# # MLP up-projection evacuation: ReLU moved to the vector engine, squaring moved to the scalar engine

A Trainium2 kernel in raw Bass, reviewed for correctness before it was run.

## The reference

~~~python
import math
import jax, jax.numpy as jnp
from jax import lax
import numpy as np
D_MODEL = 1024
BATCH = 1
SEQ = 1024
DEPTH = 2
DEC_BATCH = 1
DEC_SEQ = 32
PAST_LEN = 128
CHUNK = 64
N_META = 16
HEAD_DIM = 64
N_HEADS = 8
N_KV_HEADS = 2
N_GROUPS = N_HEADS // N_KV_HEADS
IDX_HEADS = 4
IDX_DIM = 64
ROT_DIM = HEAD_DIM // 4
ROPE_THETA = 500000.0
CONV_DIM = D_MODEL // 2
CONV_WIDTH = 3
D_FF = 4 * D_MODEL
TOPK_MAX = 256
Q_BLOCK = 128
EPS = 1e-6
Q_COLS = N_HEADS * HEAD_DIM
KV_COLS = N_KV_HEADS * HEAD_DIM
END_Q = Q_COLS
END_K = END_Q + KV_COLS
END_V = END_K + KV_COLS
END_IQ = END_V + IDX_HEADS * IDX_DIM
END_IK = END_IQ + IDX_DIM
END_IW = END_IK + IDX_HEADS
END_CB = END_IW + CONV_DIM
END_CC = END_CB + CONV_DIM
END_CX = END_CC + CONV_DIM
END_GA = END_CX + D_MODEL
D_IN = END_GA + D_MODEL
kernel_name = "hybrid_dsa_shortconv_stream_step"
def rms_norm(x, g):
    xf = x.astype(jnp.float32)
    y = xf * lax.rsqrt(jnp.mean(xf * xf, axis=-1, keepdims=True) + EPS)
    return (y * g.astype(jnp.float32)).astype(x.dtype)
def rope(x, pos):
    half = ROT_DIM // 2
    inv = jnp.exp(-math.log(ROPE_THETA) * jnp.arange(half, dtype=jnp.float32) * (2.0 / ROT_DIM))
    ang = pos.astype(jnp.float32)[:, None] * inv[None, :]
    cos = jnp.cos(ang)[None, :, None, :]
    sin = jnp.sin(ang)[None, :, None, :]
    xr = x[..., :ROT_DIM].astype(jnp.float32)
    x1, x2 = xr[..., :half], xr[..., half:]
    rot = jnp.concatenate([x1 * cos - x2 * sin, x2 * cos + x1 * sin], axis=-1).astype(x.dtype)
    return jnp.concatenate([rot, x[..., ROT_DIM:]], axis=-1)
def dsa_attend(q, qi, wi, q_chunk, k, v, ki, key_chunk, topk):
    f32 = jnp.float32
    s = jnp.einsum('bqhd,bld->bqhl', qi.astype(f32), ki.astype(f32)) * (IDX_DIM ** -0.5)
    score = jnp.einsum('bqh,bqhl->bql', wi.astype(f32), jax.nn.relu(s))
    adm = key_chunk[None, :] <= q_chunk[:, None]
    score = jnp.where(adm[None], score, -jnp.inf)
    _, idx = lax.top_k(score, topk)
    valid = key_chunk[idx] <= q_chunk[None, :, None]
    kg = jax.vmap(lambda kb, ib: kb[ib])(k, idx)
    vg = jax.vmap(lambda vb, ib: vb[ib])(v, idx)
    logits = jnp.einsum('bqhgd,bqkhd->bqhgk', q.astype(f32), kg.astype(f32)) * (HEAD_DIM ** -0.5)
    logits = jnp.where(valid[:, :, None, None, :], logits, -jnp.inf)
    p = jax.nn.softmax(logits, axis=-1)
    o = jnp.einsum('bqhgk,bqkhd->bqhgd', p, vg.astype(f32))
    return o.astype(q.dtype)
def sparse_attention(q, qi, wi, q_chunk, k, v, ki, key_chunk, topk):
    B, L = q.shape[0], q.shape[1]
    if L <= Q_BLOCK:
        return dsa_attend(q, qi, wi, q_chunk, k, v, ki, key_chunk, topk)
    nb = -(-L // Q_BLOCK)
    pad = nb * Q_BLOCK - L
    def blocks(a):
        a = jnp.pad(a, [(0, 0), (0, pad)] + [(0, 0)] * (a.ndim - 2))
        a = a.reshape((B, nb, Q_BLOCK) + a.shape[2:])
        return jnp.moveaxis(a, 1, 0)
    qc = jnp.pad(q_chunk, (0, pad), mode='edge').reshape(nb, Q_BLOCK)
    out = lax.map(lambda xs: dsa_attend(xs[0], xs[1], xs[2], xs[3], k, v, ki, key_chunk, topk),
                  (blocks(q), blocks(qi), blocks(wi), qc))
    out = jnp.moveaxis(out, 0, 1).reshape((B, nb * Q_BLOCK) + out.shape[3:])
    return out[:, :L]
def token_mixers(h, pos, q_chunk, key_chunk, k_past, v_past, ki_past, conv_past,
                 w_in, conv_w, w_attn_out, w_conv_out, w_o, topk):
    B, L, _ = h.shape
    z = h @ w_in
    q, k, v, qi, ki, wi, cb, cc, cx, ga, gb = jnp.split(
        z, [END_Q, END_K, END_V, END_IQ, END_IK, END_IW, END_CB, END_CC, END_CX, END_GA], axis=-1)
    q = rope(q.reshape(B, L, N_HEADS, HEAD_DIM), pos).reshape(B, L, N_KV_HEADS, N_GROUPS, HEAD_DIM)
    k_new = rope(k.reshape(B, L, N_KV_HEADS, HEAD_DIM), pos)
    v_new = v.reshape(B, L, N_KV_HEADS, HEAD_DIM)
    qi = rope(qi.reshape(B, L, IDX_HEADS, IDX_DIM), pos)
    ki_new = rope(ki[:, :, None, :], pos)[:, :, 0, :]
    wi = wi * (IDX_HEADS ** -0.5)
    k_all = jnp.concatenate([k_past, k_new], axis=1)
    v_all = jnp.concatenate([v_past, v_new], axis=1)
    ki_all = jnp.concatenate([ki_past, ki_new], axis=1)
    o = sparse_attention(q, qi, wi, q_chunk, k_all, v_all, ki_all, key_chunk, topk)
    y_a = o.reshape(B, L, Q_COLS) @ w_attn_out
    u = cc * cx
    u_pad = jnp.concatenate([conv_past, u], axis=1)
    conv = sum(conv_w[j] * u_pad[:, j:j + L] for j in range(CONV_WIDTH))
    y_b = (cb * conv) @ w_conv_out
    conv_new = u_pad[:, -(CONV_WIDTH - 1):]
    m = jax.nn.sigmoid(ga) * y_a + jax.nn.sigmoid(gb) * y_b
    return m @ w_o, k_new, v_new, ki_new, conv_new
def trunk_layer(x, pos, q_chunk, key_chunk, k_past, v_past, ki_past, conv_past, gains,
                w_in, conv_w, w_attn_out, w_conv_out, w_o, w_up, w_down, topk):
    a, k_new, v_new, ki_new, conv_new = token_mixers(
        rms_norm(x, gains[0]), pos, q_chunk, key_chunk, k_past, v_past, ki_past, conv_past,
        w_in, conv_w, w_attn_out, w_conv_out, w_o, topk)
    x = x + rms_norm(a, gains[1])
    f = jnp.square(jax.nn.relu(rms_norm(x, gains[2]) @ w_up)) @ w_down
    x = x + rms_norm(f, gains[3])
    return x, k_new, v_new, ki_new, conv_new
def setup_inputs(seed: int = 0) -> dict:
    key = jax.random.key(seed)
    ks = jax.random.split(key, 16)
    f32 = jnp.float32
    def nrm(k, shape, scale):
        return jax.random.normal(k, shape, f32) * scale
    return {
        "x_prompt": nrm(ks[0], (BATCH, SEQ, D_MODEL), 1.0),
        "x_sample": nrm(ks[1], (DEC_BATCH, DEC_SEQ, D_MODEL), 1.0),
        "cache_k": nrm(ks[2], (DEPTH, DEC_BATCH, PAST_LEN, N_KV_HEADS, HEAD_DIM), 1.0),
        "cache_v": nrm(ks[3], (DEPTH, DEC_BATCH, PAST_LEN, N_KV_HEADS, HEAD_DIM), 1.0),
        "cache_kidx": nrm(ks[4], (DEPTH, DEC_BATCH, PAST_LEN, IDX_DIM), 1.0),
        "state_conv": nrm(ks[5], (DEPTH, DEC_BATCH, CONV_WIDTH - 1, CONV_DIM), 1.0),
        "meta_tokens": nrm(ks[6], (N_META, D_MODEL), 1.0),
        "norm_gains": 1.0 + nrm(ks[7], (DEPTH, 4, D_MODEL), 0.05),
        "w_in": nrm(ks[8], (DEPTH, D_MODEL, D_IN), D_MODEL ** -0.5),
        "conv_w": nrm(ks[9], (DEPTH, CONV_WIDTH, CONV_DIM), CONV_WIDTH ** -0.5),
        "w_attn_out": nrm(ks[10], (DEPTH, Q_COLS, D_MODEL), Q_COLS ** -0.5),
        "w_conv_out": nrm(ks[11], (DEPTH, CONV_DIM, D_MODEL), CONV_DIM ** -0.5),
        "w_o": nrm(ks[12], (DEPTH, D_MODEL, D_MODEL), D_MODEL ** -0.5),
        "w_up": nrm(ks[13], (DEPTH, D_MODEL, D_FF), D_MODEL ** -0.5),
        "w_down": nrm(ks[14], (DEPTH, D_FF, D_MODEL), D_FF ** -0.5),
    }
def reference(x_prompt, x_sample, cache_k, cache_v, cache_kidx, state_conv, meta_tokens,
              norm_gains, w_in, conv_w, w_attn_out, w_conv_out, w_o, w_up, w_down):
    B = x_prompt.shape[0]
    xp = jnp.concatenate(
        [jnp.broadcast_to(meta_tokens[None].astype(x_prompt.dtype), (B, N_META, D_MODEL)), x_prompt], axis=1)
    T = xp.shape[1]
    pos_p = jnp.arange(T, dtype=jnp.int32)
    chunk_p = jnp.where(pos_p < N_META, -1, (pos_p - N_META) // CHUNK)
    topk_p = min(TOPK_MAX, x_prompt.shape[1] // 4)
    k_empty = jnp.zeros((B, 0, N_KV_HEADS, HEAD_DIM), xp.dtype)
    ki_empty = jnp.zeros((B, 0, IDX_DIM), xp.dtype)
    conv_zero = jnp.zeros((B, CONV_WIDTH - 1, CONV_DIM), xp.dtype)
    xs = x_sample
    S = xs.shape[1]
    P = cache_k.shape[2]
    pos_s = P + jnp.arange(S, dtype=jnp.int32)
    qchunk_s = jnp.ones((S,), jnp.int32)
    kchunk_s = jnp.concatenate([jnp.zeros((P,), jnp.int32), jnp.ones((S,), jnp.int32)])
    topk_s = min(TOPK_MAX, (P + S) // 4)
    kp, vp, kip, cp = [], [], [], []
    ksl, vsl, kisl, csl = [], [], [], []
    for l in range(DEPTH):
        xp, k_n, v_n, ki_n, c_n = trunk_layer(
            xp, pos_p, chunk_p, chunk_p, k_empty, k_empty, ki_empty, conv_zero, norm_gains[l],
            w_in[l], conv_w[l], w_attn_out[l], w_conv_out[l], w_o[l], w_up[l], w_down[l], topk_p)
        kp.append(k_n); vp.append(v_n); kip.append(ki_n); cp.append(c_n)
        xs, k_n, v_n, ki_n, c_n = trunk_layer(
            xs, pos_s, qchunk_s, kchunk_s, cache_k[l], cache_v[l], cache_kidx[l], state_conv[l], norm_gains[l],
            w_in[l], conv_w[l], w_attn_out[l], w_conv_out[l], w_o[l], w_up[l], w_down[l], topk_s)
        ksl.append(k_n); vsl.append(v_n); kisl.append(ki_n); csl.append(c_n)
    y_prompt = xp[:, N_META:]
    y_sample = xs
    return (y_prompt, y_sample,
            jnp.stack(kp), jnp.stack(vp), jnp.stack(kip), jnp.stack(cp),
            jnp.stack(ksl), jnp.stack(vsl), jnp.stack(kisl), jnp.stack(csl))
_drawn_inputs = setup_inputs
def setup_inputs(seed=0):
    import zlib
    import numpy as np
    out = dict(_drawn_inputs(seed))
    spreads = {}
    factors = {}
    for name, (base, spread) in spreads.items():
        noise = np.random.default_rng([zlib.crc32(name.encode()), seed]).standard_normal(out[name].shape)
        drawn = base * np.exp(spread * noise) if base else spread * noise
        out[name] = __import__('jax').numpy.asarray(drawn.astype(out[name].dtype))
    for name, factor in factors.items():
        out[name] = (out[name] * factor).astype(out[name].dtype)
    return out
~~~

## The kernel before

This version passed the check below.

Parts that the change does not touch are left out, as marked.

~~~python
import numpy as np
import concourse.bass as bass
from concourse import mybir
from contextlib import ExitStack
F32, F32R, U32, BF16 = mybir.dt.float32, mybir.dt.float32r, mybir.dt.uint32, mybir.dt.bfloat16
I32 = mybir.dt.int32
ALU, ACT, AX = mybir.AluOpType, mybir.ActivationFunctionType, mybir.AxisListType
P = 128
D_MODEL, SEQ, DEPTH, DEC_SEQ, PAST = 1024, 1024, 2, 32, 128
CHUNK, N_META, HD, NH, NKV, NIDX, ROT = 64, 16, 64, 8, 2, 4, 16
CONV, D_FF, TOPK_P, TOPK_S, EPS = 512, 4096, 256, 40, 1e-6
GROUP = NH // NKV
KT = D_MODEL // P
META0, NEW0 = SEQ, SEQ + N_META
NTOK = SEQ + N_META + DEC_SEQ
T, NCH = 1074, 3
CW = T // NCH
PAST0, NKEY = NTOK, NTOK + PAST
KEY0, NCOL = N_META, N_META + NKEY
SPECIAL = SEQ // P
MS = N_META + DEC_SEQ
ORDER = [SPECIAL] + list(range(SPECIAL))
ROWS = [P] * SPECIAL + [MS]
C_IK, C_K, C_V, C_IW = 768, 832, 960, 1088
QC, QG = 1092, 364
NROT = 15
NBLK = 18
NGATE, NCONV, NMERGE, NWO, NFB = 16, 12, 8, 8, 4
S_CONV, S_GATE = 0, NCONV
S_MERGE = S_GATE + NGATE
S_WO = S_MERGE + NMERGE
S_MLP = S_WO + NWO
NSLAB = S_MLP + NFB * 16
NRAW = KT + NSLAB
NDONE = NSLAB - NWO - KT
D_MLP = S_WO
EXT = [N_META + P * (i + 1) for i in range(SPECIAL)] + [MS + PAST]
RANKED = [SPECIAL] + list(range(1, SPECIAL))
SC_OFF, MB_OFF = {}, {}
# ... lines 40 to 43 left out
SC_COLS = _o
# ... lines 45 to 48 left out
MB_COLS = _o
BIG = 1e30
BITS = 31
SEARCHED = [(c, t) for c, t in enumerate(RANKED) if t not in (SPECIAL, 1)]
# ... lines 53 to 66 left out
SHIFT = [(1024 - n) // 2 if 512 < n < 640 else 0 for n in EXT]
MT_AT = (0, 32, 64)
NST = MT_AT[2] + N_META
NGRP = 9 * NKV
ROW_UNITS = [(i, g) for i in range(NGRP) for g in range(0 if EXT[ORDER[i // NKV]] <= 1024 else -1, GROUP)]
ROW_NO = {u: k for k, u in enumerate(ROW_UNITS)}
NROW = len(ROW_UNITS)
LONG = max(EXT)
PIECE = P - 8
PARTS = (0, PIECE - 1, CW - PIECE)
ITEMS = [(0, c) for c in range(NCH)] + [(j, c) for c in range(NCH) for j in range(1, KT)]
LAST = [NCH + (KT - 1) * (c + 1) - 1 for c in range(NCH)]
EVENTS = [(0, 0), (0, 1), (1, 0), (0, 2), (1, 1), (1, 2)]
SIDES = [2, 0, 1]
DOWNS = [(0, i) for i in range(NCH)] + [(j, i) for i in range(NCH) for j in range(1, KT)]
S_DOWN = S_MLP + NFB * 16 - KT
# ... lines 83 to 88 left out
CONV_STEPS = {0: (0, 0), 1: (0, 1), 4: (1, 0), 5: (1, 1), 7: (2, 0), 8: (2, 1), 11: (3, 0), 12: (3, 1)}
CONV_LOWS = {3: 0, 6: 1, 10: 2, 14: 3}
KEY_PARTS = [(META0, NTOK + PAST), (0, 2 * P), (2 * P, META0)]
# ... lines 92 to 96 left out
CONST_COLS = {"gain": DEPTH * 4 * KT, "convw": DEPTH * 3 * 4, "state": DEPTH * 4 * 2,
              "rcos": 9 * ROT, "rsin": 9 * ROT, "negk": 8, "posk": 8, "adm": EXT[SPECIAL], "ident": P}
def build(nc, d):
    ctx = ExitStack()
    with ctx:
        names = set()
        def sem(name):
            assert name not in names
            names.add(name)
            return ctx.enter_context(nc.semaphore(name))
# ... lines 107 to 121 left out
        ROW = (T * 4 + 31) // 32 * 32
# ... lines 123 to 127 left out
        X = at("X", [P, KT, T], F32, r_x)
        SC = at("SC", [P, SC_COLS], F32, r_x)
        MB = at("MB", [P, MB_COLS], BF16, r_x + SC_COLS * 4)
        r_e = r_x + SC_COLS * 4 + MB_COLS * 2 + 32
        EQ = at("EQ", [P, QC], F32, r_e)
        assert SC_COLS * 4 + MB_COLS * 2 + 32 + QC * 4 <= KT * T * 4 + 160
        GA = at("GA", [P, 2, T], F32, r_x)
        GB = at("GB", [P, 2, T], F32, r_x + 2 * ROW)
        MA = at("MA", [P, T], F32, r_x + 4 * ROW)
        MBB = at("MBB", [P, T], F32, r_x + 5 * ROW)
        MM = at("MM", [P, 2, T], F32, r_x + 6 * ROW)
# ... lines 139 to 164 left out
        AREA = [area(0, r_a, r_h), area(1, r_h, r_a)]
        PB = at("PB", [P, GROUP, LONG], F32, r_x)
# ... lines 167 to 169 left out
        V = at("V", [P, 10, NKV * HD], F32, r_q)
        IK = at("IK", [P, 2, NCOL], F32R, r_q + 10 * 256 * 4)
        SQ = at("SQ", [P, 2, T], F32, r_q)
        SS = at("SS", [P, T], F32, r_q + 2 * ROW)
        RS = at("RS", [P, T], F32, r_q + 3 * ROW)
        W = at("W", [P, 2, 2, KT, P], F32R, r_w)
        ST = at("ST", [P, NBLK, P], F32R, r_w)
        SB = at("SB", [P, QC], F32, r_w + NBLK * P * 4)
        RX = at("RX", [P, 3, QC], F32, r_w)
        assert 3 * QC * 4 <= NBLK * P * 4 + 4384
        R0 = at("R0", [P, EXT[7]], F32, r_e)
        KH = at("KH", [P, 4, P], F32R, r_w + NBLK * P * 4 + 4384)
# ... lines 182 to 184 left out
        QH = at("QH", [P, NH, P], F32R, r_m + 4160)
        PR = at("PR", [P, 3, PAST], F32, r_q + 4 * NKV * HD * 4)
        assert 4160 + 4096 <= MB_COLS * 2 and 3 * PAST <= 4 * NKV * HD
        PASS = at("PASS", [P, SC_COLS], BF16, r_q + 10 * 256 * 4)
        assert SC_COLS * 2 <= 2 * NKEY * 4
        RANK = at("RANK", [P, EXT[7]], F32, r_q + 10 * 256 * 4)
        PT = at("PT", [P, 3, 512], F32, r_q + 10 * 256 * 4)
        PTR = at("PTR", [P, 3, 512], F32R, r_q + 10 * 256 * 4)
        r_f = r_q + 10 * NKV * HD * 4
        SQE = at("SQE", [P, 2, CW], F32, r_f)
        DND = at("DND", [P, 3, PIECE], F32, r_f + 2880)
        MT = at("MT", [P, 2, GROUP, NST], F32R, r_f)
        VM = at("VM", [P, NKV * HD], F32R, r_f + 2 * GROUP * NST * 4)
# ... lines 198 to 201 left out
        RAW = own("RAW", [P, 2, QC], F32)
        IQ = own("IQ", [P, 4, P], F32R)
        RT = own("RT", [P, 2, NROT, ROT], F32)
        WI = own("WI", [P, 2, NIDX], F32)
        CST = own("CST", [P, sum(CONST_COLS.values())], F32)
# ... lines 207 to 210 left out
        SQRT = own("SQRT", [P, 1], F32)
        identr = own("identr", [P, P], F32R)
        ones = own("ones", [P, P], F32)
        MEANC = own("MEANC", [P, 3, 6], F32)
        TU = own("TU", [P, 8], U32)
        TX = own("TX", [P, 8], U32)
        TC = own("TC", [P, 8], U32)
        CNT = own("CNT", [P, 8], F32)
        NEED = own("NEED", [P, 8], F32)
        LEAST = own("LEAST", [P, 3 * GROUP], F32)
        TAIL = own("TAIL", [P, GROUP], F32)
        DEN = own("DEN", [P, 3 * GROUP], F32)
        RDEN = own("RDEN", [P, 3 * GROUP], F32)
        CO = own("CO", [P, 4, 4], F32)
        TOP = own("TOP", [P, 8], F32)
        KTH = own("KTH", [P, 2], F32)
        PS = ctx.enter_context(nc.psum_tensor("PS", [P, 8, 512], F32))
        def bank(b, n=3):
            return PS[:, b:b + n, 0:CW]
        def ch(ap):
            return ap.rearrange("p (c n) -> p c n", c=NCH)
        flat = PS[:, :, :].rearrange("p b n -> p (b n)")
# ... lines 233 to 239 left out
        raw_split = sem("raw_split")
        slab_done = sem("slab_done")
        ditem_done, ditem_drained = sem("ditem_done"), sem("ditem_drained")
        dsq_made, dsq_added, sqe_made, sqe_added = (
# ... lines 244 to 256 left out
        mt_clear, vm_made, mt_hi, mt_made = sem("mt_clear"), sem("vm_made"), sem("mt_hi"), sem("mt_made")
        qs_stored, ks_stored, meta_keys = sem("qs_stored"), sem("ks_stored"), sem("meta_keys")
        idx_done, idx_relu, idx_added = sem("idx_done"), sem("idx_relu"), sem("idx_added")
        topk_step = sem("topk_step")
        gates_drained, gates_stored = sem("gates_drained"), [sem("gates_stored0"), sem("gates_stored1")]
        cc_drained, conv_drained, conv_step = sem("cc_drained"), sem("conv_drained"), sem("conv_step")
        conv_hi, conv_lo, conv_out = sem("conv_hi"), sem("conv_lo"), sem("conv_out")
        conv_tap = sem("conv_tap")
        qs_in, ks_in = [sem("qs_in0"), sem("qs_in1"), sem("qs_in2")], [sem("ks_in%d" % i) for i in range(len(KEY_PARTS))]
        logit_done, masked, tail_masked = sem("logit_done"), sem("masked"), sem("tail_masked")
        exp_done, rden_made, p_ready = sem("exp_done"), sem("rden_made"), sem("p_ready")
        turned_p, pt_made, pv_done = sem("turned_p"), sem("pt_made"), sem("pv_done")
        o_made, o_hi, o_lo = sem("o_made"), sem("o_hi"), sem("o_lo")
        pads_zero, mask0 = sem("pads_zero"), sem("mask0")
        gate_in = [sem("gate_in0"), sem("gate_in1")]
        half_done = sem("half_done")
        item_done, item_drained = sem("item_done"), sem("item_drained")
        sqc_made, sqc_added, sqd_made, sqd_added = (
            sem("sqc_made"), sem("sqc_added"), sem("sqd_made"), sem("sqd_added"))
        sumc_done, meanc_made, stdc_done, rsc_step, dnc_made, rsc_bcast, rsc_copied = (
            sem("sumc_done"), sem("meanc_made"), sem("stdc_done"), sem("rsc_step"), sem("dnc_made"),
            sem("rsc_bcast"), sem("rsc_copied"))
        mid_scaled, x_mid, mid_stored, h2_hi = (
            sem("mid_scaled"), sem("x_mid"), sem("mid_stored"), sem("h2_hi"))
        xt_mid = sem("xt_mid")
        half_drained, merge_step, merge_drained, m_hi, m_lo = (
            sem("half_drained"), sem("merge_step"), sem("merge_drained"), sem("m_hi"), sem("m_lo"))
        up_scaled = sem("up_scaled")
        up_drained, up_sq, a_hi, a_lo = sem("up_drained"), sem("up_sq"), sem("a_hi"), sem("a_lo")
        down_drained = sem("down_drained")
        y_out = sem("y_out")
        N_TOP = {SPECIAL: TOPK_S // 8 * 2, 1: (EXT[1] - TOPK_P) // 8 * 2 + 3}
        N_TOPK = 8 + sum(N_TOP.values()) + 8 * 7 + 1 + len(SEARCHED) * (BITS + 1) + 4 + 2 * BITS
        half_h = sem("half_h")
        STEPS = [(a, kv, kt) for a in range(9) for kv in range(NKV) for kt in range(len(key_tiles(ORDER[a])))]
        NU = len(STEPS)
        def rows_at(u):
            a, kv, kt = STEPS[u]
            n = len(key_tiles(ORDER[a]))
            return [(j, g) for j, g in ROW_UNITS if j == NKV * a + kv + 2 and min(max(g, 0), n - 1) == kt]
        ENDS = [u + 1 for u, (_, _, kt) in enumerate(STEPS) if u + 1 == NU or STEPS[u + 1][2] == 0]
        def raw_q(l, k):
            return RX[:, k - 2, :] if l == 0 and 2 <= k < 5 else RAW[:, k % 2, :]
        block = ctx.enter_context(nc.Block())
        @block.sync
        def _(sp):
            sp.dma_start(X[:, 4:KT, side(0)], d["xT"][:, 4:KT, side(0)]).then_inc(x_in[0], 16)
            sp.dma_start(CST[:, :], d["consts"]).then_inc(inputs_in, 16)
            sp.wait_ge(x_in[0], 32)
            for l in range(DEPTH):
                for k in range(KT):
                    if l == 0 and k in (1, 3):
                        i = (k + 1) // 2
                        sp.dma_start(X[:, :, side(i)], d["xT"][:, :, side(i)]).then_inc(x_in[i], 16)
                    if l == 0 and 2 <= k < 5:
# ... lines 312 to 336 left out
        def _(g_):
# ... lines 338 to 345 left out
            def wq_lo(l, k):
                WQ = AREA[l][0]
# ... lines 348 to 362 left out
            for l in range(DEPTH):
# ... lines 364 to 382 left out
                def split_slabs(g0, g1, other=0):
                    with g_.Fori(g0, g1) as g:
                        for s in range(2):
                            g_.wait_ge(raw_in[s], (l * (NRAW // 2) + KT // 2 + g + 1) * 16)
                            g_.wait_ge(slab_done, l * NDONE + g * 2 + s - 1 - other)
                            split(W[:, s, 0, :, :].rearrange("p k n -> p (k n)"),
                                  W[:, s, 1, :, :].rearrange("p k n -> p (k n)"),
                                  RAW[:, s, 0:KT * P], l * NSLAB + g * 2 + s + 1)
                split_slabs(2, S_WO // 2)
                for j in range(KT + 2):
                    i = S_WO + j
                    g_.wait_ge(raw_in[i % 2], (l * (NRAW // 2) + KT // 2 + i // 2 + 1) * 16)
                    if j == 0:
                        g_.wait_ge(slab_done, l * NDONE + S_WO - 1)
                        hi, lo = W[:, 0, 0, :, :], W[:, 0, 1, :, :]
                    elif j < KT:
                        g_.wait_ge(slab_done, l * NDONE + S_WO)
                        hi, lo = WR[:, j - 1, 0, :, :], WR[:, j - 1, 1, :, :]
                    else:
                        g_.wait_ge(item_done, l * len(ITEMS) + NCH)
                        g_.wait_ge(slab_done, l * NDONE + S_WO)
                        hi, lo = W[:, j - KT, 0, :, :], W[:, j - KT, 1, :, :]
                    split(hi.rearrange("p k n -> p (k n)"), lo.rearrange("p k n -> p (k n)"),
# ... lines 406 to 419 left out
                for j in range(KT):
                    i = S_DOWN + j
                    g_.wait_ge(raw_in[i % 2], (l * (NRAW // 2) + KT // 2 + i // 2 + 1) * 16)
                    if j == 0:
                        g_.wait_ge(slab_done, (l + 1) * NDONE - 1)
                        hi, lo = W[:, 0, 0, :, :], W[:, 0, 1, :, :]
                    else:
                        g_.wait_ge(slab_done, (l + 1) * NDONE)
                        hi, lo = WD[:, j - 1, 0, :, :], WD[:, j - 1, 1, :, :]
                    split(hi.rearrange("p k n -> p (k n)"), lo.rearrange("p k n -> p (k n)"),
# ... lines 430 to 439 left out
        def _(pe):
            def slab(l, i, s, b0, act, ks=range(KT), signal=True):
                ks = list(ks)
                for k in ks:
                    last = slab_step(s, b0, act, k, k == ks[0], k == ks[-1])
                last.then_inc(slab_done if signal else half_done, 1)
            def slab_step(s, b0, act, k, first, last):
                for w, a in ((0, 0), (0, 1), (1, 0)):
# ... lines 448 to 478 left out
            def first_slabs(act, ready, drained):
                for s in range(2):
                    drained(s)
                    for k in range(KT):
                        if s == 0:
                            ready(k)
                        last = slab_step(s, 3 * s, act, k, k == 0, k == KT - 1)
                    last.then_inc(slab_done, 1)
            def slab_in(l, i):
                pe.wait_ge(raw_split, l * NRAW + KT + i + 3)
# ... lines 489 to 515 left out
            for l in range(DEPTH):
# ... lines 517 to 596 left out
                def early(i, k0, k1):
# ... lines 598 to 610 left out
                    if k1 == KT:
                        last.then_inc(slab_done, 1)
                for n in range(9):
                    pe.wait_ge(st_hi, (l * 9 + n + 1) * 3)
# ... lines 615 to 655 left out
                for s in range(2):
                    slab_in(l, S_GATE + NGATE - 2 + s)
                    pe.wait_ge(gates_drained, (l + 1) * NGATE - 1 + s)
                    for k in range(KT):
                        last = slab_step(s, 3 - 3 * s, H, k, k == 0, k == KT - 1)
                        if s and k in (4, 5):
                            last.then_inc(half_h, 1)
                    last.then_inc(slab_done, 1)
                pe.wait_ge(gates_drained, (l + 1) * NGATE + 2)
                pe.wait_ge(v_put, (l + 1) * 9)
# ... lines 666 to 797 left out
                up_item(1, 1, range(KT))
                up_item(0, 2, range(KT)).then_inc(slab_done, 1)
                up_item(1, 2, range(KT)).then_inc(slab_done, 1)
                chunk_sums(l, 5)
                def up_pair(b):
# ... lines 803 to 806 left out
                def rest_of_up(b, g0=1):
                    with pe.Fori(g0, 4) as g:
                        for s in range(2):
                            slab_in(l, S_MLP + b * 16 + g * 2 + s)
                            pe.wait_ge(up_drained, (l * NFB + b) * 8 + g * 2 + s + 1)
                            slab(l, g, s, 3 * s, H)
                def all_down(b):
                    def a_ready(k):
                        pe.wait_ge(a_hi, (l * NFB + b) * 8 + k + 1)
                        pe.wait_ge(a_lo, (l * NFB + b) * 8 + k + 3)
                    def up_banks(s):
                        slab_in(l, S_MLP + b * 16 + 8 + s)
                        pe.wait_ge(up_drained, (l * NFB + b) * 8 + 8 + s + 1)
                    first_slabs(A, a_ready, up_banks)
                    with pe.Fori(1, 4) as g:
# ... lines 822 to 825 left out
                for s in range(2):
                    slab_in(l, S_MLP + 2 + s)
                    pe.wait_ge(up_drained, l * NFB * 8 + 2 + s + 1)
                    for k in range(KT):
                        if s == 0 and k == 4:
                            chunk_broadcast(l, 5)
                        last = slab_step(s, 3 * s, H, k, k == 0, k == KT - 1)
                    last.then_inc(slab_done, 1)
                rest_of_up(0, 2)
                all_down(0)
# ... lines 836 to 841 left out
                slab_in(l, S_DOWN)
                pe.wait_ge(up_drained, (l + 1) * NFB * 8 + 1)
                for k in range(KT):
                    pe.wait_ge(a_hi, (l * NFB + NFB - 1) * 8 + k + 1)
                    pe.wait_ge(a_lo, (l * NFB + NFB - 1) * 8 + k + 3)
                    for i in range(NCH):
                        last = item(W[:, 0], i, 0, SIDES[i], A, [k], 0, KT - 1)
                        if k == KT - 1:
                            last.then_inc(ditem_done, 1)
                pe.wait_ge(up_drained, (l + 1) * NFB * 8 + 2)
                for n, (j, i) in enumerate(DOWNS):
                    if j == 0:
# ... lines 854 to 876 left out
        def _(act):
# ... lines 878 to 889 left out
            def edge_squares(l, i, js):
                for j in js:
# ... lines 892 to 896 left out
                    if n >= 2:
                        act.wait_ge(sqe_added, n - 1)
                    nc.scalar.activation(SQE[:, j % 2, :], X[:, j, side(i)], ACT.Square).then_inc(sqe_made, 1)
                    if l and j == KT - 1:
                        act.dma_start(d["x_keep"][:, :, side(i)], X[:, :, side(i)]).then_inc(edge_stored, 16)
            def h_rows(l, i, js):
                H, HN = AREA[l][12:14]
# ... lines 904 to 916 left out
            def past(l):
                act.wait_ge(a_lo, l * NFB * 8 + 2)
                act.dma_start(V[:, 9, :], d["past_v"][l:l + 1].rearrange("a p x n -> p (a x n)")).then_inc(past_in, 16)
                act.dma_start(PR[:, :, :], d["past_k"][l:l + 1].rearrange("a p x n -> p (a x) n")).then_inc(past_in, 16)
# ... lines 921 to 945 left out
            for l in range(DEPTH):
# ... lines 947 to 1002 left out
                def cc_copy(j):
                    act.wait_ge(slab_done, l * NDONE + S_CONV + 3 * j + 1)
                    if j:
                        act.wait_ge(conv_drained, l * 8 + 2 * j - 1)
                    copy(ch(CC[:, :]), bank(conv_bank(3 * j))).then_inc(cc_drained, 1)
                if l == 0:
                    copy_out(0)
# ... lines 1010 to 1023 left out
                for n, t in enumerate(ORDER):
                    m, nn = ROWS[t], l * 9 + n
                    act.wait_ge(turned, l * 27 + 3 * n + 1)
                    if n:
                        act.wait_ge(idx_done, l * 32 + 4 * max(n - 1, 1))
                    if n:
                        act.wait_ge(qs_stored, nn * 16)
# ... lines 1031 to 1070 left out
                def gate(g, s, rows):
                    act.wait_ge(slab_done, l * NDONE + S_GATE + g * 2 + s + 1)
                    act.wait_ge(gates_stored[s], (l * 8 + g + 1) * 16)
                    nc.scalar.activation(ch(GS[:, s, :]), bank(3 - 3 * s), ACT.Sigmoid)\
                        .then_inc(gates_drained, 1)
                    act.wait_ge(gates_drained, l * NGATE + g * 2 + s + 3)
# ... lines 1077 to 1163 left out
                def wo_item(n):
                    j, c = ITEMS[n]
                    act.wait_ge(item_done, l * len(ITEMS) + n + 1)
                    if l or n >= 3:
                        act.wait_ge(sqc_added, l * len(ITEMS) + n - 2)
                    nc.scalar.activation(SQC[:, n % 3, :], PS[:, n % 6, 0:CW], ACT.Square).then_inc(sqc_made, 1)
                    copy(X[:, j, c * CW:(c + 1) * CW], PS[:, n % 6, 0:CW]).then_inc(item_drained, 1)
                def kept(ap, c):
                    return ap[:, :, c * CW:(c + 1) * CW]
                def mid_load(c):
                    act.dma_start(kept(HN, c), kept(d["x_keep"] if l else d["xT"], c)).then_inc(xt_mid, 16)
                def std_c(e):
                    mean_root(mid_no(l, e), PS[0:PIECE, 6, e * 3:e * 3 + 3])
                def rs_c(e):
                    c = EVENTS[e][1]
                    act.wait_ge(rsc_bcast, mid_no(l, e) + 1)
                    copy(RS[:, c * CW:(c + 1) * CW], PS[:, 7, 0:CW]).then_inc(rsc_copied, 1)
                def h2_rows(c, js):
                    for j in js:
# ... lines 1183 to 1187 left out
                        if i >= 2:
                            act.wait_ge(sqd_added, i - 1)
                        nc.scalar.activation(SQD[:, j % 2, :], X[:, j, cols], ACT.Square).then_inc(sqd_made, 1)
                        if j == KT - 1:
                            act.dma_start(kept(d["x_keep"], c), kept(X, c)).then_inc(mid_stored, 16)
# ... lines 1193 to 1196 left out
                for n in range(len(ITEMS)):
                    wo_item(n)
                    if n in LAST:
                        mid_load(LAST.index(n))
                    if n == LAST[0] + 1:
                        std_c(0)
                    if n == LAST[0] + 2:
                        rs_c(0)
                    if LAST[0] + 2 <= n < LAST[0] + 6:
                        h2_rows(0, range(2 * (n - LAST[0] - 2), 2 * (n - LAST[0] - 2) + 2))
                    if n == LAST[1] + 1:
                        std_c(1)
                    if n == LAST[1] + 2:
                        rs_c(1)
                    if n == LAST[1] + 3:
                        std_c(2)
                    if LAST[1] + 2 <= n < LAST[1] + 6:
                        h2_rows(1, range(2 * (n - LAST[1] - 2), 2 * (n - LAST[1] - 2) + 2))
                    if n == LAST[1] + 5:
                        rs_c(2)
                std_c(3)
                rs_c(3)
                h2_rows(2, range(2))
                std_c(4)
                h2_rows(2, range(2, 3))
                rs_c(4)
                h2_rows(2, range(3, KT))
                def relu(i, s):
                    nc.scalar.activation(ch(SQ[:, s, :]), bank(3 * s), ACT.Relu).then_inc(up_drained, 1)
                def a_hi_row(i, jj, s):
                    act.wait_ge(up_sq, l * 32 + i + 1)
                    copy(A[:, 0, jj, :].rearrange("p a n -> p (a n)"), SQ[:, s, :]).then_inc(a_hi, 1)
                for s in range(2):
                    act.wait_ge(slab_done, l * NDONE + D_MLP + s + 1)
                    act.wait_ge(a_lo, l * 32 + s + 1)
                    relu(s, s)
                    if s == 0:
                        std_c(5)
                rs_c(5)
                for s in range(2):
                    a_hi_row(s, slice(s, s + 1), s)
                def up_evacuations(b, g0):
                    with act.Fori(g0, 4) as g:
                        for s in range(2):
                            i = b * 8 + g * 2 + s
                            act.wait_ge(slab_done, l * NDONE + D_MLP + b * 16 + g * 2 + s + 1)
                            act.wait_ge(a_lo, l * 32 + i + 1)
                            relu(i, s)
                            a_hi_row(i, bass.ds(g * 2 + s, 1), s)
                up_evacuations(0, 1)
                with act.Fori(1, NFB) as b:
                    up_evacuations(b, 0)
                nc.scalar.activation(SQRT[:, :], cst["ident"][:, 0:1], ACT.Sqrt)
                act.wait_ge(mid_stored, (l + 1) * NCH * 16)
                def down_square(m):
                    i, j = divmod(m, KT)
                    n = i if j == 0 else NCH + (KT - 1) * i + j - 1
                    act.wait_ge(ditem_drained, l * len(DOWNS) + n + 1)
                    if m >= 2:
                        act.wait_ge(dsq_added, l * len(DOWNS) + m - 1)
                    nc.scalar.activation(PS[:, 4 + m % 2, 0:CW], X[:, j, side(i)], ACT.Square).then_inc(dsq_made, 1)
                def edge_load(i):
                    act.dma_start(ALO[:, :, side(i)], d["x_keep"][:, :, side(i)]).then_inc(xt_edge, 16)
                def y_store(i, parts):
                    w = KT // parts
                    for p in range(parts):
                        act.wait_ge(x_edge, (l * NCH + i) * KT + (p + 1) * w)
                        act.dma_start(d["yT"][:, p * w:(p + 1) * w, side(i)], X[:, p * w:(p + 1) * w, side(i)])\
                           .then_inc(y_out, 16)
                more = l + 1 < DEPTH
                for n, (j, i) in enumerate(DOWNS):
                    if j == 0:
                        continue
                    if j == 1:
                        down_square(i * KT)
# ... lines 1272 to 1303 left out
        def _(dve):
            V_ = nc.vector
# ... lines 1306 to 1333 left out
            def edge_rows(l, i, js, add=False):
                ALO = AREA[l - 1][2]
# ... lines 1336 to 1348 left out
            def hn_rows(l, i, js):
                H, HN = AREA[l][12:14]
# ... lines 1351 to 1381 left out
            def mid_rows(l, c, js):
# ... lines 1383 to 1391 left out
                for j in js:
                    V_.scalar_tensor_tensor(X[:, j, cols], X[:, j, cols],
                                            cst["gain"][:, l * 32 + 8 + j:l * 32 + 9 + j],
                                            RS[:, cols], ALU.mult, ALU.mult).then_inc(mid_scaled, 1)
                    if j > 1:
                        lo(j - 2)
# ... lines 1398 to 1402 left out
            V_.memset(CNT[:], 0.0).then_inc(consts_ready, 1)
            for s_ in (a_lo, down_drained):
                dve.sem_inc(s_, 2)
            for s_ in (merge_drained, half_drained):
# ... lines 1407 to 1415 left out
            for l in range(DEPTH):
                (WQ, A, ALO, CU, CY, CB, CC, GS, WR, SQC, SQD, DNC, H, HN, KS, QS, PA, O2, WD, WE) = AREA[l]
                def rotate(n):
# ... lines 1419 to 1431 left out
                    if n > 1:
                        dve.wait_ge(idx_added, l * 32 + 4 * max(n - 2, 1))
                    V_.tensor_copy(WI[0:m, n % 2, :], SB[0:m, C_IW:QC]).then_inc(wi_copied, 1)
                    dve.wait_ge(rope_step, (nn + 1) * 3)
# ... lines 1436 to 1491 left out
                def conv_input(j):
# ... lines 1493 to 1500 left out
                    dve.wait_ge(cc_drained, l * 4 + j + 1)
                    dve.wait_ge(slab_done, l * NDONE + S_CONV + 3 * j + 2)
                    by_segment(lambda tok, col, n: (CU[:, col:col + n], CC[:, tok:tok + n]),
                               conv_bank(3 * j + 1)).then_inc(conv_drained, 1)
# ... lines 1505 to 1514 left out
                def conv_gate(j):
                    dve.wait_ge(conv_tap, l * 12 + j * 3 + 3)
                    dve.wait_ge(slab_done, l * NDONE + S_CONV + 3 * j + 3)
                    by_segment(lambda tok, col, n: (CB[:, tok:tok + n], CY[:, col - 2:col - 2 + n]),
                               conv_bank(3 * j + 2)).then_inc(conv_drained, 1)
# ... lines 1520 to 1537 left out
                def kth_large(t, n):
                    m, e, copy = ROWS[t], EXT[t], RANK
                    cur = row(t)
                    for i in range(n // 8):
                        did(V_.max(TOP[0:m, :], cur))
                        settled()
                        if i < n // 8 - 1:
# ... lines 1545 to 1549 left out
                def kth_small(t, n):
# ... lines 1551 to 1554 left out
                    for i in range(n // 8):
                        did(V_.max(TOP[0:m, :], cur))
                        settled()
                        did(V_.match_replace(cur, TOP[0:m, :], cur, -3e38))
                        settled()
                    did(V_.max(TOP[0:m, :], cur))
                    settled()
                    did(V_.tensor_scalar(KTH[0:m, 1:2], TOP[0:m, 0:1], -1.0, None, ALU.mult))
                    settled()
                def make_mask(c, t):
# ... lines 1565 to 1572 left out
                    if t == SPECIAL:
                        did(V_.tensor_tensor_scan(rank[:, MS:e], eq[:, MS:e], eq[:, MS:e], 0.0,
                                                  ALU.add, ALU.max))
                        settled()
                        did(V_.tensor_tensor_scan(rank[:, 0:MS], eq[:, 0:MS], eq[:, 0:MS], rank[:, e - 1:e],
                                                  ALU.add, ALU.max))
                    else:
                        did(V_.tensor_tensor_scan(rank, eq, eq, 0.0, ALU.add, ALU.max))
                    settled()
                    did(V_.scalar_tensor_tensor(eq, rank, NEED[0:m, c:c + 1], eq, ALU.is_le, ALU.mult))
# ... lines 1583 to 1706 left out
                for u, (a, kv, kt) in enumerate(STEPS):
                    i, n, rows = NKV * a + kv, len(key_tiles(ORDER[a])), rows_at(u)
                    for x in range(max(len(rows), len(behind), 1)):
                        if x < len(rows):
                            mask_row(*rows[x])
# ... lines 1712 to 1725 left out
                with dve.Fori(0, NMERGE // 2) as g:
                    for s in range(2):
                        n = l * NMERGE + g * 2 + s
                        dve.wait_ge(half_done, n + 1)
                        dve.wait_ge(gate_in[s], (l * 4 + g + 1) * 32)
                        V_.tensor_tensor(ch(MBB[:, :]), bank(3), ch(GB[:, s, :]), ALU.mult)\
                            .then_inc(merge_drained, 1)
                        dve.wait_ge(slab_done, l * NDONE + S_MERGE + g * 2 + s + 1)
                        V_.tensor_tensor(ch(MA[:, :]), bank(0), ch(GA[:, s, :]), ALU.mult)\
                            .then_inc(half_drained, 1)
                        dve.wait_ge(merge_drained, n + 2)
# ... lines 1737 to 1741 left out
                                         MM[:, s, :],
                                         H[:, 0, bass.ds(g * 2 + s, 1), :].bitcast(F32)
                                         .rearrange("p a n -> p (a n)"), ALU.subtract).then_inc(m_lo, 1)
                for n in range(len(ITEMS)):
                    add_item(l, n)
                    if n == LAST[0] + 1:
                        inv_rms_c(l, 0)
                    if LAST[0] + 2 <= n < LAST[0] + 6:
                        mid_rows(l, 0, range(2 * (n - LAST[0] - 2), 2 * (n - LAST[0] - 2) + 2))
                    if n == LAST[1] + 1:
                        inv_rms_c(l, 1)
                    if LAST[1] + 2 <= n < LAST[1] + 6:
                        mid_rows(l, 1, range(2 * (n - LAST[1] - 2), 2 * (n - LAST[1] - 2) + 2))
                    if n == LAST[1] + 3:
                        inv_rms_c(l, 2)
                inv_rms_c(l, 3)
                mid_rows(l, 2, range(3))
                inv_rms_c(l, 4)
                mid_rows(l, 2, range(3, KT))
                inv_rms_c(l, 5)
                dve.wait_ge(rsc_copied, (l + 1) * 6)
                dve.wait_ge(mid_stored, (l + 1) * NCH * 16)
                def up(b):
                    with dve.Fori(0, 4) as g:
                        for s in range(2):
                            i = l * 32 + b * 8 + g * 2 + s
                            jj = bass.ds(g * 2 + s, 1)
                            dve.wait_ge(up_drained, i + 3)
                            V_.tensor_tensor(SQ[:, s, :], SQ[:, s, :], RS[:, :], ALU.mult).then_inc(up_scaled, 1)
                            dve.wait_ge(up_scaled, i + 1)
                            V_.tensor_tensor(SQ[:, s, :], SQ[:, s, :], SQ[:, s, :], ALU.mult).then_inc(up_sq, 1)
                            dve.wait_ge(up_sq, i + 1)
                            dve.wait_ge(a_hi, i + 1)
                            V_.tensor_tensor(A[:, 1, jj, :].rearrange("p a n -> p (a n)"), SQ[:, s, :],
                                             A[:, 0, jj, :].bitcast(F32).rearrange("p a n -> p (a n)"),
                                             ALU.subtract).then_inc(a_lo, 1)
                def down(b, j, s, first=False):
                    row_ = X[:, bass.ds(j, 1), :].rearrange("p a (c n) -> p (a c) n", c=NCH)
                    dve.wait_ge(slab_done, l * NDONE + D_MLP + b * 16 + 8 + j + 1)
                    if first:
                        V_.tensor_copy(row_, bank(3 * s)).then_inc(down_drained, 1)
                    else:
                        V_.tensor_tensor(row_, row_, bank(3 * s), ALU.add).then_inc(down_drained, 1)
                up(0)
                with dve.Fori(0, 4) as g:
                    for s in range(2):
                        down(0, g * 2 + s, s, True)
                with dve.Fori(1, NFB - 1) as b:
                    up(b)
                    with dve.Fori(0, 4) as g:
                        for s in range(2):
                            down(b, g * 2 + s, s)
                up(NFB - 1)
                def down_add(n):
                    j, i = DOWNS[n]
                    x = X[:, j, side(i)]
                    dve.wait_ge(ditem_done, l * len(DOWNS) + n + 1)
                    V_.tensor_tensor(x, x, PS[:, n % 4, 0:CW], ALU.add).then_inc(ditem_drained, 1)
                def square_add(m):
# ... lines 1801 to 1890 left out
OUTS = {"yT": (P, KT, T), "kvi": (DEPTH, NTOK, C_IW - C_IK), "conv_o": (DEPTH, P, 4, 4)}
def program(nc, arrays):
    d = {k: nc.dram_tensor("in_" + k, v.shape, F32, kind="ExternalInput").ap() for k, v in arrays.items()}
    for k, shape in OUTS.items():
        d[k] = nc.dram_tensor("out_" + k, shape, F32, kind="ExternalOutput").ap()
    d["x_keep"] = nc.dram_tensor("x_keep", (P, KT, T), F32, kind="Internal").ap()
    d["qs_keep"] = nc.dram_tensor("qs_keep", (9, P, NH, P), F32, kind="Internal").ap()
    d["ks_keep"] = nc.dram_tensor("ks_keep", (P, 4, NKEY), F32, kind="Internal").ap()
    d["gates"] = nc.dram_tensor("gates", (NGATE, P, T), F32, kind="Internal").ap()
# ... lines 1900 to 1916 left out
~~~

## The change

The change shortens the chain that turns each up-projection slab into the high and low parts of the squared ReLU. One vector instruction now reads the PSUM banks, applies max with 0 and multiplies by the per-token scale `RS`. The scalar engine then squares the row in place and makes the high copy, and the vector engine subtracts it to get the low part. This removes one vector pass per slab and the semaphore `up_scaled`.

~~~diff
--- before.py
+++ after.py
@@ -280,9 +280,8 @@
             sem("mid_scaled"), sem("x_mid"), sem("mid_stored"), sem("h2_hi"))
         xt_mid = sem("xt_mid")
         half_drained, merge_step, merge_drained, m_hi, m_lo = (
             sem("half_drained"), sem("merge_step"), sem("merge_drained"), sem("m_hi"), sem("m_lo"))
-        up_scaled = sem("up_scaled")
         up_drained, up_sq, a_hi, a_lo = sem("up_drained"), sem("up_sq"), sem("a_hi"), sem("a_lo")
         down_drained = sem("down_drained")
         y_out = sem("y_out")
         N_TOP = {SPECIAL: TOPK_S // 8 * 2, 1: (EXT[1] - TOPK_P) // 8 * 2 + 3}
@@ -1220,29 +1219,24 @@
                 std_c(4)
                 h2_rows(2, range(2, 3))
                 rs_c(4)
                 h2_rows(2, range(3, KT))
-                def relu(i, s):
-                    nc.scalar.activation(ch(SQ[:, s, :]), bank(3 * s), ACT.Relu).then_inc(up_drained, 1)
+                def square(i, s):
+                    act.wait_ge(up_drained, l * 32 + i + 3)
+                    nc.scalar.activation(SQ[:, s, :], SQ[:, s, :], ACT.Square).then_inc(up_sq, 1)
                 def a_hi_row(i, jj, s):
                     act.wait_ge(up_sq, l * 32 + i + 1)
                     copy(A[:, 0, jj, :].rearrange("p a n -> p (a n)"), SQ[:, s, :]).then_inc(a_hi, 1)
-                for s in range(2):
-                    act.wait_ge(slab_done, l * NDONE + D_MLP + s + 1)
-                    act.wait_ge(a_lo, l * 32 + s + 1)
-                    relu(s, s)
-                    if s == 0:
-                        std_c(5)
+                std_c(5)
                 rs_c(5)
                 for s in range(2):
+                    square(s, s)
                     a_hi_row(s, slice(s, s + 1), s)
                 def up_evacuations(b, g0):
                     with act.Fori(g0, 4) as g:
                         for s in range(2):
                             i = b * 8 + g * 2 + s
-                            act.wait_ge(slab_done, l * NDONE + D_MLP + b * 16 + g * 2 + s + 1)
-                            act.wait_ge(a_lo, l * 32 + i + 1)
-                            relu(i, s)
+                            square(i, s)
                             a_hi_row(i, bass.ds(g * 2 + s, 1), s)
                 up_evacuations(0, 1)
                 with act.Fori(1, NFB) as b:
                     up_evacuations(b, 0)
@@ -1765,13 +1759,12 @@
                     with dve.Fori(0, 4) as g:
                         for s in range(2):
                             i = l * 32 + b * 8 + g * 2 + s
                             jj = bass.ds(g * 2 + s, 1)
-                            dve.wait_ge(up_drained, i + 3)
-                            V_.tensor_tensor(SQ[:, s, :], SQ[:, s, :], RS[:, :], ALU.mult).then_inc(up_scaled, 1)
-                            dve.wait_ge(up_scaled, i + 1)
-                            V_.tensor_tensor(SQ[:, s, :], SQ[:, s, :], SQ[:, s, :], ALU.mult).then_inc(up_sq, 1)
-                            dve.wait_ge(up_sq, i + 1)
+                            dve.wait_ge(slab_done, l * NDONE + D_MLP + b * 16 + g * 2 + s + 1)
+                            dve.wait_ge(a_lo, i + 1)
+                            V_.scalar_tensor_tensor(ch(SQ[:, s, :]), bank(3 * s), 0.0, ch(RS[:, :]), ALU.max, ALU.mult)\
+                                .then_inc(up_drained, 1)
                             dve.wait_ge(a_hi, i + 1)
                             V_.tensor_tensor(A[:, 1, jj, :].rearrange("p a n -> p (a n)"), SQ[:, s, :],
                                              A[:, 0, jj, :].bitcast(F32).rearrange("p a n -> p (a n)"),
                                              ALU.subtract).then_inc(a_lo, 1)
~~~

## The check

The check is the build for the chip, then a run in the instruction-level simulator with its race detector on. The run must end, and the outputs must be finite and agree with the reference within bounds. The ways it can end:

A. it passes
B. a data race: two accesses to the same memory (SBUF, PSUM or DRAM) that nothing orders, a PSUM bank conflict among them
C. a semaphore race: a wait that different increments can meet, or an increment or clear that is not ordered with a wait and can change what the wait sees
D. deadlock or hang: instructions wait on each other for ever, whether the build finds the cycle, the simulator stops, or the run times out
E. NaN or inf turns up in an output or on the way
F. wrong values: finite, but they differ from the reference by more than the check allows
G. a read of memory that was never written or still holds another tile's data, or an access out of bounds
H. the build refuses the kernel: no space, an operand or instruction that the hardware rules do not allow, or a check of the builder such as low-precision accumulation
I. the chip stops the program with an error

## The review, before the run

**Order between PE, ACT and DVE at the start of the MLP (least trusted).** The evacuation of an up slab used to be a plain ReLU on ACT that did not need `RS`. It is now a DVE instruction that multiplies by `RS`, so freeing PSUM depends on the last column chunk's scale. The question is who produces that scale and when.

- DVE reaches `up(0)` only after `dve.wait_ge(rsc_copied, (l + 1) * 6)`. For l = 0 that needs six copies, and the sixth is `rs_c(5)`.
- ACT's `rs_c(5)` begins with `act.wait_ge(rsc_bcast, mid_no(l, e) + 1)`, so it needs PE's sixth broadcast.
- PE issues that broadcast as `chunk_broadcast(l, 5)` inside the third up slab, at `s == 0 and k == 4`. This comes after `pe.wait_ge(up_drained, l * NFB * 8 + 2 + s + 1)`, which for l = 0, s = 0 is `up_drained >= 3`.

The starting value of `up_drained` follows from the old and new waits. The consumer of slab i waits for `i + 3`, and the last slab (i = 63) needs 66 from 64 increments, so the semaphore starts at 2. A value of 3 therefore means slab 0 has been drained.

Before the change, ACT's `relu(0, 0)` gave that increment ahead of `rs_c(5)`, so PE went on to the broadcast. Now the only remaining source is DVE's `scalar_tensor_tensor(...).then_inc(up_drained, 1)`, which sits behind the `rsc_copied` wait.

The cycle is:
- PE holds at `up_drained` = 2, wanting 3.
- DVE holds at `rsc_copied` = 5, wanting 6.
- ACT holds at `rsc_bcast` = 5, wanting 6, which only PE can give.

The diff leaves PE untouched, and the broadcast for event 5 stays behind the wait. `std_c(5)` and `inv_rms_c(l, 5)` can both finish, because `chunk_sums(l, 5)` precedes PE's wait. They do not break the cycle. It closes in layer 0, before any MLP output exists.

**Steady-state counts, if the start were passed.** For slab i:
- DVE waits for `slab_done` and for `a_lo >= i + 1`. `a_lo` starts at 2, so this means slab i-2 has left `SQ[:, s]`.
- DVE raises `up_drained` to i + 3, and ACT's `square` waits for exactly that.
- `up_sq` reaches i + 1, the copy raises `a_hi` to i + 1, and DVE's subtraction waits for it.

Each of `up_drained`, `up_sq`, `a_hi` and `a_lo` gets one increment per slab, 32 per layer. These counts agree.

**Buffers.** `SQ[:, s]` goes from the DVE write to the ACT square, the ACT copy and the DVE subtraction, each behind its own wait. DVE's `a_hi` wait also covers the square, because the ACT copy itself waits for `up_sq`. `RS` is complete before its first read in `up(0)`, thanks to the same `rsc_copied` wait that closes the cycle.

**PSUM.** DVE reads banks 0-2 or 3-5 only after `slab_done`, and PE rewrites them only after `up_drained`. The stage 5 statistics use banks 6 and 7. No bank conflict follows from the change.

**Operands.** `scalar_tensor_tensor` has one PSUM tensor, one SBUF tensor and an immediate. By the Trainium skill's "PSUM — Partial Sum Buffer" page, VectorE may take one tensor input from PSUM, so this is legal. All three views are [128, 3, 358] and fp32.

**Numerics.** max(x, 0)·RS, then squared, is the same function as before. `Square` is already used on ACT in this phase.

**Semaphore ownership.** The initial 2 on `up_drained` is in code not shown, perhaps on ACT, while DVE now adds the rest. Any DVE increment lies far downstream of ACT's start-up code, so this is a small risk. Execution also stops before the first such increment.

**Removed semaphore.** `up_scaled` has no user left in the lines shown.

Chances: A 3%, B 1%, C 3%, D 90%, E 0%, F 1%, G 1%, H 1%, I 0%.

Forecast: D.

## The result

The version deadlocked.

~~~text
DeadlockException: Deadlock detected!
simulate(): machine quiescent with 46 timeline(s) still parked — deadlock:
  core 0 I-15873: parked on SemWait { wait: SyncWait { sync_type: semaphore, id: 199, ant_name: Some("rsc_bcast"), wait_mode: sem_ge_imm, wait_value: Some(9), wait_reg: None }, receive_overhead_ns: 8 }
  core 0 I-15875: parked on DeviceAcquire { device: Engine { engine: Activation, component: WAIT_STAGE }, role: OTHER, parts: DeviceParts { mask: 65535, mode: 0 } }
  core 0 I-15877: parked on DeviceAcquire { device: Engine { engine: Activation, component: WAIT_STAGE }, role: OTHER, parts: DeviceParts { mask: 65535, mode: 0 } }
  core 0 I-15879: parked on DeviceAcquire { device: Engine { engine: Activation, component: WAIT_STAGE }, role: OTHER, parts: DeviceParts { mask: 65535, mode: 0 } }
  core 0 I-15881: parked on DeviceAcquire { device: Engine { engine: Activation, component: WAIT_STAGE }, role: OTHER, parts: DeviceParts { mask: 65535, mode: 0 } }
  core 0 I-15883: parked on DeviceAcquire { device: Engine { engine: Activation, component: WAIT_STAGE }, role: OTHER, parts: DeviceParts { mask: 65535, mode: 0 } }
  core 0 I-19711: parked on SemWait { wait: SyncWait { sync_type: semaphore, id: 200, ant_name: Some("rsc_copied"), wait_mode: sem_ge_imm, wait_value: Some(6), wait_reg: None }, receive_overhead_ns: 11 }
  core 0 I-22722: parked on SemWait { wait: SyncWait { sync_type: semaphore, id: 112, ant_name: Some("raw_split"), wait_mode: sem_ge_reg, wait_value: None, wait_reg: Some("SP_tmp_177") }, receive_overhead_ns: 0 }
  core 0 I-466: parked on SemWait { wait: SyncWait { sync_type: semaphore, id: 113, ant_name: Some("slab_done"), wait_mode: sem_ge_reg, wait_value: None, wait_reg: Some("Pool_tmp_463") }, receive_overhead_ns: 35 }
  core 0 I-468: parked on DeviceAcquire { device: Engine { engine: Pool, component: WAIT_STAGE }, role: OTHER, parts: DeviceParts { mask: 65535, mode: 0 } }
  core 0 I-5334: parked on DeviceAcquire { device: Engine { engine: PE, component: WAIT_STAGE }, role: OTHER, parts: DeviceParts { mask: 65535, mode: 0 } }
  core 0 I-5334: parked on SemWait { wait: SyncWait { sync_type: semaphore, id: 211, ant_name: Some("up_drained"), wait_mode: sem_ge_imm, wait_value: Some(3), wait_reg: None }, receive_overhead_ns: 29 }
  core 0 I-5335: parked on DeviceAcquire { device: Engine { engine: PE, component: WAIT_STAGE }, role: OTHER, parts: DeviceParts { mask: 65535, mode: 0 } }
  core 0 I-5336: parked on DeviceAcquire { device: Engine { engine: PE, component: WAIT_STAGE }, role: OTHER, parts: DeviceParts { mask: 65535, mode: 0 } }
[cut]
~~~

## The repair

A later version passed the same check. Against the failing version:

~~~diff
--- before.py
+++ after.py
@@ -275,18 +275,19 @@
             sem("sqc_made"), sem("sqc_added"), sem("sqd_made"), sem("sqd_added"))
         sumc_done, meanc_made, stdc_done, rsc_step, dnc_made, rsc_bcast, rsc_copied = (
             sem("sumc_done"), sem("meanc_made"), sem("stdc_done"), sem("rsc_step"), sem("dnc_made"),
             sem("rsc_bcast"), sem("rsc_copied"))
         mid_scaled, x_mid, mid_stored, h2_hi = (
             sem("mid_scaled"), sem("x_mid"), sem("mid_stored"), sem("h2_hi"))
         xt_mid = sem("xt_mid")
         half_drained, merge_step, merge_drained, m_hi, m_lo = (
             sem("half_drained"), sem("merge_step"), sem("merge_drained"), sem("m_hi"), sem("m_lo"))
+        up_scaled = sem("up_scaled")
         up_drained, up_sq, a_hi, a_lo = sem("up_drained"), sem("up_sq"), sem("a_hi"), sem("a_lo")
         down_drained = sem("down_drained")
         y_out = sem("y_out")
         N_TOP = {SPECIAL: TOPK_S // 8 * 2, 1: (EXT[1] - TOPK_P) // 8 * 2 + 3}
         N_TOPK = 8 + sum(N_TOP.values()) + 8 * 7 + 1 + len(SEARCHED) * (BITS + 1) + 4 + 2 * BITS
         half_h = sem("half_h")
         STEPS = [(a, kv, kt) for a in range(9) for kv in range(NKV) for kt in range(len(key_tiles(ORDER[a])))]
         NU = len(STEPS)
         def rows_at(u):
@@ -1220,21 +1221,27 @@
                 h2_rows(2, range(2, 3))
                 rs_c(4)
                 h2_rows(2, range(3, KT))
                 def square(i, s):
                     act.wait_ge(up_drained, l * 32 + i + 3)
                     nc.scalar.activation(SQ[:, s, :], SQ[:, s, :], ACT.Square).then_inc(up_sq, 1)
                 def a_hi_row(i, jj, s):
                     act.wait_ge(up_sq, l * 32 + i + 1)
                     copy(A[:, 0, jj, :].rearrange("p a n -> p (a n)"), SQ[:, s, :]).then_inc(a_hi, 1)
-                std_c(5)
+                for s in range(2):
+                    act.wait_ge(slab_done, l * NDONE + D_MLP + s + 1)
+                    act.wait_ge(a_lo, l * 32 + s + 1)
+                    nc.scalar.activation(ch(SQ[:, s, :]), bank(3 * s), ACT.Relu).then_inc(up_drained, 1)
+                    if s == 0:
+                        std_c(5)
                 rs_c(5)
                 for s in range(2):
+                    act.wait_ge(up_scaled, l * 2 + s + 1)
                     square(s, s)
                     a_hi_row(s, slice(s, s + 1), s)
                 def up_evacuations(b, g0):
                     with act.Fori(g0, 4) as g:
                         for s in range(2):
                             i = b * 8 + g * 2 + s
                             square(i, s)
                             a_hi_row(i, bass.ds(g * 2 + s, 1), s)
                 up_evacuations(0, 1)
@@ -1749,39 +1756,47 @@
                     if n == LAST[1] + 3:
                         inv_rms_c(l, 2)
                 inv_rms_c(l, 3)
                 mid_rows(l, 2, range(3))
                 inv_rms_c(l, 4)
                 mid_rows(l, 2, range(3, KT))
                 inv_rms_c(l, 5)
                 dve.wait_ge(rsc_copied, (l + 1) * 6)
                 dve.wait_ge(mid_stored, (l + 1) * NCH * 16)
-                def up(b):
-                    with dve.Fori(0, 4) as g:
+                def up_lo(i, jj, s):
+                    dve.wait_ge(a_hi, i + 1)
+                    V_.tensor_tensor(A[:, 1, jj, :].rearrange("p a n -> p (a n)"), SQ[:, s, :],
+                                     A[:, 0, jj, :].bitcast(F32).rearrange("p a n -> p (a n)"),
+                                     ALU.subtract).then_inc(a_lo, 1)
+                def first_up():
+                    for s in range(2):
+                        dve.wait_ge(up_drained, l * 32 + s + 3)
+                        V_.tensor_tensor(SQ[:, s, :], SQ[:, s, :], RS[:, :], ALU.mult).then_inc(up_scaled, 1)
+                        up_lo(l * 32 + s, slice(s, s + 1), s)
+                def up(b, g0=0):
+                    with dve.Fori(g0, 4) as g:
                         for s in range(2):
                             i = l * 32 + b * 8 + g * 2 + s
                             jj = bass.ds(g * 2 + s, 1)
                             dve.wait_ge(slab_done, l * NDONE + D_MLP + b * 16 + g * 2 + s + 1)
                             dve.wait_ge(a_lo, i + 1)
                             V_.scalar_tensor_tensor(ch(SQ[:, s, :]), bank(3 * s), 0.0, ch(RS[:, :]), ALU.max, ALU.mult)\
                                 .then_inc(up_drained, 1)
-                            dve.wait_ge(a_hi, i + 1)
-                            V_.tensor_tensor(A[:, 1, jj, :].rearrange("p a n -> p (a n)"), SQ[:, s, :],
-                                             A[:, 0, jj, :].bitcast(F32).rearrange("p a n -> p (a n)"),
-                                             ALU.subtract).then_inc(a_lo, 1)
+                            up_lo(i, jj, s)
                 def down(b, j, s, first=False):
                     row_ = X[:, bass.ds(j, 1), :].rearrange("p a (c n) -> p (a c) n", c=NCH)
                     dve.wait_ge(slab_done, l * NDONE + D_MLP + b * 16 + 8 + j + 1)
                     if first:
                         V_.tensor_copy(row_, bank(3 * s)).then_inc(down_drained, 1)
                     else:
                         V_.tensor_tensor(row_, row_, bank(3 * s), ALU.add).then_inc(down_drained, 1)
-                up(0)
+                first_up()
+                up(0, 1)
                 with dve.Fori(0, 4) as g:
                     for s in range(2):
                         down(0, g * 2 + s, s, True)
                 with dve.Fori(1, NFB - 1) as b:
                     up(b)
                     with dve.Fori(0, 4) as g:
                         for s in range(2):
                             down(b, g * 2 + s, s)
                 up(NFB - 1)
~~~

## Which parts matter

Each of these was run through the same check:

- only the part of the repair at lines 284 to 284 (from `up_drained, up_sq, a_hi, a_lo = sem("up_drained"), sem("up_sq"), sem("`) of the failing version: deadlocked, as before
- the repair without its part at lines 1229 to 1232 (from `std_c(5)`) of the failing version: deadlocked, as before
- the repair without its part at lines 1767 to 1770 (from `dve.wait_ge(a_hi, i + 1)`) of the failing version: passed the check
- the repair without its part at lines 1778 to 1778 (from `up(0)`) of the failing version: failed with a data race ("PsumBankConflict: PSUM bank conflict (core 0): DVE READ(PS) and the earlier PE WRITE(PS) both use PSUM bank 0, partitions 0-31, and nothing orders them: the earlier instruction is PE instruction #5037 and engine DVE is only synchronized with PE instructions through #5024. Two engines may not access one 2048-byte PSUM bank within the same 32-partition quadrant at the same time, reads included and whether or not their bytes overlap (here partitions 0-127 on PE and 0-127 on DVE): the bank is one single-ported RAM per partition and the hardware does not arbi")

## Why

The fault is a wait cycle through three engines in layer 0. The change moved the evacuation of the first two up slabs from before the last `RS` chunk to after it, while PE still makes that chunk's broadcast wait for the evacuation.

Code order on each engine:
- **PE:** `chunk_sums(l, 5)` comes first. Then comes `pe.wait_ge(up_drained, l * NFB * 8 + 2 + s + 1)`, which is 3 for l = 0, s = 0. `chunk_broadcast(l, 5)` comes after that wait, inside the same slab at `s == 0 and k == 4`.
- **ACT:** `std_c(5)`, then `rs_c(5)`, which waits on `rsc_bcast` before it raises `rsc_copied`. `square(0, 0)` follows.
- **DVE:** `inv_rms_c(l, 5)`, then `dve.wait_ge(rsc_copied, (l + 1) * 6)`. `up(0)` follows, and its `scalar_tensor_tensor` is now what raises `up_drained`.

So PE waits for DVE's drain of slab 0, DVE waits for ACT's sixth copy, and ACT waits for PE's broadcast. Each holder's increment lies behind its own wait.

The three heads of the message fit:
- `up_drained` with `wait_value: Some(3)` is PE's third slab.
- `rsc_copied` with 6 is DVE's gate. The five earlier `rs_c` calls can supply only 5.
- `rsc_bcast` with 9 fits `rs_c(5)` if `mid_no(0, 5)` is 8. Its body is left out.

The `raw_split` and `slab_done` waits fit engines starved behind the cycle.

The PE wait itself is needed. Slab 2 goes to banks 0 to 2, which hold slab 0. The old ReLU broke the cycle because it needs no `RS` and ran on ACT before `rs_c(5)`.

The repair restores this for slabs 0 and 1. ACT again runs `ACT.Relu` and raises `up_drained` before `rs_c(5)`. DVE's `first_up` later scales `SQ` by `RS` in place, and the fused path starts at `up(0, 1)`. This is a cure: PE's third slab no longer depends on the last broadcast.

What the runs decide:
- The part at line 284, alone, still deadlocks. It only declares `up_scaled`.
- Without the part at lines 1229 to 1232, the kernel still deadlocks. The ACT ReLU is missing, and `first_up` would itself wait for `up_drained` to reach 3.
- Without the part at line 1778, `up(0)` stays. ACT frees bank 0, PE moves on to write slab 2, and DVE still reads slab 0 from PSUM. The tool reports a PSUM bank conflict on bank 0. That read lies behind the `rsc_copied` wait, so the ReLU gets past the first cycle, but without the switch to `first_up` the kernel still fails. By the code, nothing would raise `up_scaled` in that variant either.
- Without the part at lines 1767 to 1770, the check passes. Calling `up_lo` there is only a refactoring.

`act.wait_ge(up_scaled, l * 2 + s + 1)` has a role of its own. For slabs 0 and 1, ACT's own ReLU already satisfies the `up_drained` wait in `square`, so that wait no longer shows that DVE has scaled the row. The counts agree at two per layer.

Not settled:
- The repair without the `up_scaled` wait alone was not run. That part holds both the wait and the ReLU.
- Moving `chunk_broadcast(l, 5)` ahead of PE's `up_drained` wait would break the cycle by the code order. That is not run.
- The lines that give `up_drained` its starting value are left out. A start of 2 is inferred from the `+ 3` waits.

## On a chip

It would hang on a chip too, because the three semaphore waits can never be met on any timing. The page "Debugging Trainium Hangs" of the Trainium skill lists an unsatisfiable set of semaphore waits as a cause of kernel hangs and gives a runtime timeout as the symptom. No chip run is shown.

## The review in hindsight

The review was right in letter and cause. The deciding step was to ask who produces the `RS` that the new evacuation needs, and to follow that back to PE: "PE issues that broadcast as `chunk_broadcast(l, 5)` inside the third up slab". Having found the broadcast behind the `up_drained` wait, it checked whether any increment other than DVE's could reach 3.

It also closed the side doors that could have hidden the cycle. `chunk_sums(l, 5)` precedes PE's wait, so `std_c(5)` and `inv_rms_c(l, 5)` can finish without breaking the loop. The old `relu(0, 0)` is named as the increment that used to come first, and the repair puts that back for the first two slabs.

One detail is wrong. "ACT holds at `rsc_bcast` = 5, wanting 6" treats `mid_no(l, e)` as e, although its body is left out. The tool shows a wait for 9, so the count carries an offset. The cycle does not depend on the offset. The `rsc_copied` numbers, 5 against 6, do follow from the `rs_c` calls, and the wait for 6 is in the message.

## What to carry to other kernels

When work that frees a PSUM bank moves to another engine or gains an operand, list the new waits in front of it. Then trace their producers back through every engine, and check that none sits behind the wait for that bank on the engine that fills it. Look hardest at the first trips, where a peeled prologue often overlaps the stage before, because the steady-state counts can all agree while the start deadlocks. If an early release is put back for those trips, the later reader must take its data from the copy, not from the freed bank; the run that kept `up(0)` raced for that reason.
